# A change to a kernel

A Trainium2 kernel in Tile for eight cores. Each change is traced through the code before it is run; then its result is given, and at the end why.

## The inputs

From the reference program:

~~~python
D_MODEL = 2048
BATCH = 1
SEQ = 256
DEPTH = 2
N_EVEN = (DEPTH + 1) // 2
N_ODD = DEPTH // 2
A_KEY = 128
A_VAL = 128
A_HEADS = D_MODEL // A_VAL
A_KDIM = A_HEADS * A_KEY
A_WIDTH = A_HEADS * A_VAL
A_CHUNK = 64
A_F_MIN = 1e-6
B_HEAD_DIM = 64
B_WIDTH = D_MODEL
B_HEADS = B_WIDTH // B_HEAD_DIM
B_GROUPS = 4
B_STATE = 128
B_CONV = 4
B_CHUNK = 128
B_CONV_CH = B_WIDTH + 2 * B_GROUPS * B_STATE
EVEN_IN_SIZES = (A_KDIM, A_KDIM, A_WIDTH, A_WIDTH, B_WIDTH, B_CONV_CH, B_HEADS)
EVEN_IN = sum(EVEN_IN_SIZES)
EVEN_MIX = A_WIDTH + B_WIDTH
C_WIDTH = D_MODEL
C_KERNEL = 31
FFN_HIDDEN = -(-8 * D_MODEL // (3 * 256)) * 256
RMS_EPS = 1e-6
LN_EPS = 1e-5
kernel_name = 'hgrn2_mamba2_conformer_hybrid'
~~~

The reference program's inputs, by name, type and shape, before any split over the cores:

~~~text
x: bfloat16 [1, 256, 2048]
mix_pre_g: bfloat16 [2, 2048]
mix_post_g: bfloat16 [2, 2048]
ffn_pre_g: bfloat16 [2, 2048]
ffn_post_g: bfloat16 [2, 2048]
hgrn_lb_logits: bfloat16 [1, 2048]
even_w_in: bfloat16 [1, 2048, 13344]
hgrn_norm_g: bfloat16 [1, 2048]
ssd_conv_w: bfloat16 [1, 4, 3072]
ssd_conv_b: bfloat16 [1, 3072]
ssd_dt_bias: bfloat16 [1, 32]
ssd_a_log: bfloat16 [1, 32]
ssd_d: bfloat16 [1, 32]
ssd_norm_g: bfloat16 [1, 2048]
even_w_out: bfloat16 [1, 4096, 2048]
conf_w1: bfloat16 [1, 2048, 4096]
conf_b1: bfloat16 [1, 4096]
conf_dw_w: bfloat16 [1, 31, 2048]
conf_dw_b: bfloat16 [1, 2048]
conf_ln_g: bfloat16 [1, 2048]
conf_ln_b: bfloat16 [1, 2048]
conf_w2: bfloat16 [1, 2048, 2048]
conf_b2: bfloat16 [1, 2048]
ffn_w_gate: bfloat16 [2, 2048, 5632]
ffn_w_up: bfloat16 [2, 2048, 5632]
ffn_w_down: bfloat16 [2, 5632, 2048]
~~~

## The kernel

This version passes the check below.

~~~python
import numpy as np
import ml_dtypes
import concourse.bass as bass
from concourse import mybir
BF = mybir.dt.bfloat16
F32 = mybir.dt.float32
I32 = mybir.dt.int32
I16 = mybir.dt.int16
ALU = mybir.AluOpType
ACT = mybir.ActivationFunctionType
GROUPS = [list(range(8))]
ALL8 = ("core_a", "core_b", "hbm")
LEVELS = (4, 8, 16, 32, 64, 128)
def input_shard_spec():
    return {
        "ffn_w_gate": (None, None, ALL8),
        "ffn_w_up": (None, None, ALL8),
        "ffn_w_down": (None, ALL8, None),
        "conf_w2": (None, ALL8, None),
        "conf_dw_w": (None, None, ALL8),
        "conf_dw_b": (None, ALL8),
        "conf_ln_g": (None, ALL8),
        "conf_ln_b": (None, ALL8),
        "hgrn_norm_g": (None, ALL8),
        "ssd_norm_g": (None, ALL8),
        "ssd_dt_bias": (None, ALL8),
        "ssd_a_log": (None, ALL8),
        "ssd_d": (None, ALL8),
    }
def const_table():
    cols = {}
    parts = []
    at = 0
    def put(name, arr):
        nonlocal at
        cols[name] = (at, arr.shape[1])
        parts.append(arr.astype(np.float32).astype(ml_dtypes.bfloat16))
        at += arr.shape[1]
    i = np.arange(128)
    s, t = i[:, None], i[None, :]
    put("ident", (s == t))
    put("tri", (s <= t))
    put("sel", (s % 16 == i[None, :16]))
    put("m4", (s // 4 == t // 4) & (s <= t))
    for b in LEVELS[1:]:
        put("m%d" % b, (s // b == t // b) & (s % b < b // 2) & (t % b >= b // 2))
    return np.ascontiguousarray(np.concatenate(parts, axis=1)), cols
def kernel(tc, ins, outs):
    nc = tc.nc
    out = outs[0]
    ins = {n: v[tuple([slice(None)] * len(v.shape))] for n, v in ins.items()}
    pid = nc.partition_id()
    ctab, ccol = const_table()
    cdram = nc.inline_tensor(ctab, name="ctab")
    pair = np.zeros((8, 8), np.float32)
    for c in range(8):
        pair[c, (c // 2) * 2:(c // 2) * 2 + 2] = 1.0 / 512
    pdram = nc.inline_tensor(pair, name="pairtab")
    from contextlib import ExitStack
    es = ExitStack()
    with es:
        cp = es.enter_context(tc.sbuf_pool(name="const", bufs=1))
        wp = es.enter_context(tc.sbuf_pool(name="weights", bufs=13))
        ap_ = es.enter_context(tc.sbuf_pool(name="acts", bufs=1))
        st = es.enter_context(tc.sbuf_pool(name="small", bufs=2))
        pm = es.enter_context(tc.psum_pool(name="pmm", bufs=5))
        ps = es.enter_context(tc.psum_pool(name="psm", bufs=3))
        V, S, G, T, SY = nc.vector, nc.scalar, nc.gpsimd, nc.tensor, nc.sync
        def mmt(name="mm"):
            return pm.tile([128, 512], F32, name=name, tag="mm")
        def smt(name="sm"):
            return ps.tile([128, 512], F32, name=name, tag="sm")
        def wtile():
            return wp.tile([128, 4096], BF, name="w", tag="w")
        def rsqrt(dst, ms, n, eps, scale=1.0):
            x = st.tile([128, n], F32, name="rx_x", tag="rs_x%d" % n)
            S.activation(x[:], ms, ACT.Ln, bias=eps_ap[eps], scale=scale)
            S.activation(dst, x[:], ACT.Exp, scale=-0.5)
        eps_ap = {}
        for e_ in (1e-6, 1e-5):
            t_ = cp.tile([128, 1], F32, name="eps%d" % len(eps_ap))
            V.memset(t_[:], e_)
            eps_ap[e_] = t_[:]
        S.preload_act_table_set("natural_log_exp_and_others")
        def scratch(dtype, sizes):
            w = wtile()[:]
            if dtype == F32:
                w = w.bitcast(F32)
            o, at = [], 0
            for n in sizes:
                o.append(w[:, at:at + n])
                at += n
            return o
        xt = wtile()[:].rearrange("p (a d) -> p a d", a=2)
        xv = ins["x"][0].rearrange("(a p) d -> p a d", p=128)
        for a in range(2):
            SY.dma_start(out=xt[:, a, :], in_=xv[:, a, :])
        cst = cp.tile([128, ctab.shape[1]], BF, name="cst")
        S.dma_start(out=cst[:], in_=cdram[:, :])
        def C(name):
            a, n = ccol[name]
            return cst[:, a:a + n]
        stA = cp.tile([128, 128], BF, name="stA")
        for i, nm in enumerate(("mix_pre_g", "mix_post_g", "ffn_pre_g", "ffn_post_g")):
            S.dma_start(out=stA[32 * i:32 * i + 32, :], in_=ins[nm].rearrange("l (k p) -> (l k) p", p=128))
        w_in = ins["even_w_in"][0].rearrange("(k p) c -> p k c", p=128)
        def load_in(base, width, step=None):
            w = wtile()
            v = w[:].rearrange("p (k c) -> p k c", k=16)
            for k in range(0, 16, 8):
                SY.dma_start(out=v[:, k:k + 8, :width], in_=w_in[:, k:k + 8, bass.ds(base + pid * (step or width), width)])
            return v
        wf = load_in(2048, 256)
        wdt = cp.tile([128, 16, 4], BF, name="wdt")
        SY.dma_start(out=wdt[:], in_=w_in[:, :, bass.ds(13312 + pid * 4, 4)])
        wq = load_in(0, 256)
        wbc = wtile()[:].rearrange("p (k c) -> p k c", k=16)
        for j in range(2):
            SY.dma_start(out=wbc[:, :, j * 128:(j + 1) * 128], in_=w_in[:, :, bass.ds(12288 + 512 * j + (pid // 2) * 128, 128)])
        wxs = load_in(10240, 256)
        dtb = cp.tile([128, 4], BF, name="dtb")
        G.dma_start(out=dtb[:], in_=ins["ssd_dt_bias"].broadcast_to([128, 4]))
        alog = cp.tile([128, 4], BF, name="alog")
        G.dma_start(out=alog[:], in_=ins["ssd_a_log"].broadcast_to([128, 4]))
        dsk = cp.tile([128, 4], BF, name="dsk")
        G.dma_start(out=dsk[:], in_=ins["ssd_d"].broadcast_to([128, 4]))
        stC = cp.tile([5, 512], BF, name="stC")
        for r_, n_, nm in ((0, 4, "ssd_conv_w"), (4, 1, "ssd_conv_b")):
            src = ins[nm][0] if n_ == 4 else ins[nm]
            G.dma_start(out=stC[r_:r_ + n_, 0:256], in_=src[:, bass.ds(pid * 256, 256)])
            G.dma_start(out=stC[r_:r_ + n_, 256:384], in_=src[:, bass.ds(2048 + (pid // 2) * 128, 128)])
            G.dma_start(out=stC[r_:r_ + n_, 384:512], in_=src[:, bass.ds(2560 + (pid // 2) * 128, 128)])
        stB = cp.tile([128, 128], BF, name="stB")
        V.memset(stB[:], 0.0)
        rows = {}
        r_at = 0
        def prow(name, ap, n):
            nonlocal r_at
            rows[name] = r_at
            G.dma_start(out=stB[r_at:r_at + n, :], in_=ap)
            r_at += n
        prow("ag", ins["hgrn_norm_g"].rearrange("a (c p) -> (a c) p", p=128), 2)
        prow("bg", ins["ssd_norm_g"].rearrange("a (c p) -> (a c) p", p=128), 2)
        prow("b1a", ins["conf_b1"][0:1, bass.ds(pid * 256, 256)].rearrange("a (c p) -> (a c) p", p=128), 2)
        prow("b1g", ins["conf_b1"][0:1, bass.ds(2048 + pid * 256, 256)].rearrange("a (c p) -> (a c) p", p=128), 2)
        prow("lng", ins["conf_ln_g"].rearrange("a (c p) -> (a c) p", p=128), 2)
        prow("lnb", ins["conf_ln_b"].rearrange("a (c p) -> (a c) p", p=128), 2)
        prow("b2", ins["conf_b2"].rearrange("a (c p) -> (a c) p", p=128), 16)
        prow("dw", ins["conf_dw_w"][0].rearrange("k (c p) -> (k c) p", p=128), 62)
        assert r_at <= 128, r_at
        dwb = cp.tile([1, 256], BF, name="dwb")
        G.dma_start(out=dwb[:], in_=ins["conf_dw_b"])
        psel = cp.tile([128, 8], F32, name="psel")
        G.dma_start(out=psel[:], in_=pdram[bass.ds(pid, 1), :].broadcast_to([128, 8]))
        xo = wtile()[0:32, 0:2048]
        for a in range(2):
            G.dma_start(out=xo[16 * a:16 * a + 16, :], in_=ins["x"][0, bass.ds(pid * 16 + 128 * a, 16), :])
        wv = load_in(4096, 256)
        wz = load_in(8192, 256)
        wgt = load_in(6144, 256)
        wo_d = ins["even_w_out"][0]
        wo = []
        for j in range(2):
            w = wtile()[:].rearrange("p (k c) -> p k c", k=2)
            SY.dma_start(out=w, in_=wo_d[bass.ds(2048 * j + pid * 256, 256), :].rearrange("(k p) c -> p k c", p=128))
            wo.append(w)
        def load_ffn(l):
            g = ins["ffn_w_gate"][l].rearrange("(k p) c -> p k c", p=128)
            u = ins["ffn_w_up"][l].rearrange("(k p) c -> p k c", p=128)
            gu = []
            for j in range(2):
                pr = []
                for src in (g, u):
                    w = wtile()[:].rearrange("p (k c) -> p k c", k=16)
                    SY.dma_start(out=w, in_=src[:, :, j * 256:(j + 1) * 256])
                    pr.append(w)
                for c in range(2):
                    gu.append((pr[0][:, :, c * 128:(c + 1) * 128], pr[1][:, :, c * 128:(c + 1) * 128]))
            w = wtile()[:].rearrange("p (k c) -> p k c", k=16)
            SY.dma_start(out=w[:, :, 0:128], in_=g[:, :, 512:640])
            SY.dma_start(out=w[:, :, 128:256], in_=u[:, :, 512:640])
            gu.append((w[:, :, 0:128], w[:, :, 128:256]))
            w = wtile()[:].rearrange("p (k c) -> p k c", k=16)
            SY.dma_start(out=w[:, :, 0:64], in_=g[:, :, 640:704])
            SY.dma_start(out=w[:, :, 64:128], in_=u[:, :, 640:704])
            gu.append((w[:, :, 0:128], None))
            dn = []
            d = ins["ffn_w_down"][l]
            for j in range(2):
                w = wtile()[:].rearrange("p (k c) -> p k c", k=2)
                SY.dma_start(out=w, in_=d[j * 256:(j + 1) * 256, :].rearrange("(k p) c -> p k c", p=128))
                dn += [w[:, 0, :], w[:, 1, :]]
            w = wtile()[:].rearrange("p (k c) -> p k c", k=2)
            SY.dma_start(out=w[:, 0, :], in_=d[512:640, :])
            SY.dma_start(out=w[0:64, 1, :], in_=d[640:704, :])
            dn += [w[:, 0, :], w[0:64, 1, :]]
            return gu, dn
        idb = C("ident")
        selb = C("sel")
        trif = cp.tile([128, 128], F32, name="trif")
        V.tensor_copy(trif[:], C("tri"))
        onesM = cp.tile([128, 128], BF, name="onesM")
        V.memset(onesM[:], 1.0 / 2048)
        ones1 = cp.tile([128, 128], F32, name="ones1")
        V.memset(ones1[:], 1.0)
        onesb = cp.tile([1, 128], BF, name="onesb")
        V.memset(onesb[:], 1.0)
        u0T = wtile()[:].rearrange("p (k t) -> p k t", k=16)
        ss0 = st.tile([128, 2], F32, name="ss0")
        junk = ap_.tile([128, 2048], BF, name="junk", tag="rx", bufs=2)
        S.activation(junk[:], xt[:, 0, :], ACT.Square, accum_out=ss0[:, 0:1])
        junk2 = ap_.tile([128, 2048], BF, name="junk2", tag="rx", bufs=2)
        V.scalar_tensor_tensor(junk2[:], xt[:, 1, :], 1.0, xt[:, 1, :], ALU.mult, ALU.mult, accum_out=ss0[:, 1:2])
        pA = cp.tile([128, 128], F32, name="pA")
        pB = cp.tile([128, 128], F32, name="pB")
        def param_transpose(src, dst):
            tp = ps.tile([128, 128], BF, name="tpp", tag="sm")
            T.transpose(tp[:], src[:], idb[:])
            V.tensor_copy(dst[:], tp[:])
        param_transpose(stA, pA)
        r0 = st.tile([128, 2], F32, name="r0")
        xsc = []
        for a in range(2):
            rsqrt(r0[:, a:a + 1], ss0[:, a:a + 1], 1, 1e-6, scale=1.0 / 2048)
            xs_ = ap_.tile([128, 2048], BF, name="xscaled", tag="ut", bufs=2)
            V.tensor_scalar(xs_[:], xt[:, a, :], r0[:, a:a + 1], None, ALU.mult)
            xsc.append(xs_)
        for q in range(4):
            tp = pm.tile([128, 4, 256], BF, name="tp", tag="mm")
            for a in range(2):
                for k in range(4):
                    T.transpose(tp[:, k, a * 128:(a + 1) * 128], xsc[a][:, (q * 4 + k) * 128:(q * 4 + k + 1) * 128], idb[:])
            for k in range(4):
                kt = q * 4 + k
                if k % 2 == 0:
                    V.tensor_scalar(u0T[:, kt, :], tp[:, k, :], pA[:, kt:kt + 1], None, ALU.mult)
                else:
                    S.activation(u0T[:, kt, :], tp[:, k, :], ACT.Copy, scale=pA[:, kt:kt + 1])
        pC = cp.tile([128, 4, 5], F32, name="pC")
        tp = ps.tile([128, 4, 6], BF, name="tpp", tag="sm")
        for c in range(4):
            T.transpose(tp[:, c, 0:5], stC[:, c * 128:(c + 1) * 128], idb[0:5, 0:5])
        V.tensor_copy(pC[:], tp[:, :, 0:5])
        def gvec(which, l):
            return pA[:, which * 32 + l * 16:which * 32 + l * 16 + 16]
        def pcol(name, c=0):
            return pB[:, rows[name] + c:rows[name] + c + 1]
        cdiag = cp.tile([128, 16, 128], BF, name="cdiag")
        for k in range(4):
            for c in range(4):
                V.tensor_scalar(cdiag[:, c * 4 + k, :], idb[:], pC[:, c, k:k + 1], None, ALU.mult)
        def proj_cm(dst, w, c):
            for k in range(16):
                T.matmul(dst, lhsT=w[:, k, c * 128:(c + 1) * 128], rhs=u0T[:, k, :], start=(k == 0), stop=(k == 15))
        act_order = tc.manual_schedule(engines={mybir.EngineType.Activation})
        act_order.__enter__()
        pf = mmt("pf")
        pf2 = mmt("pf2")
        for k in range(16):
            for c, p_ in ((0, pf), (1, pf2)):
                T.matmul(p_[:, 0:256], lhsT=wf[:, k, c * 128:(c + 1) * 128], rhs=u0T[:, k, :], start=(k == 0), stop=(k == 15))
        pdt = smt("pdt")
        for a in range(2):
            for k in range(16):
                T.matmul(pdt[:, a * 4:a * 4 + 4], lhsT=u0T[:, k, a * 128:(a + 1) * 128], rhs=wdt[:, k, :], start=(k == 0), stop=(k == 15))
        pq = mmt("pq")
        for c in range(2):
            proj_cm(pq[:, c * 256:(c + 1) * 256], wq, c)
        fc, ef, nl, B = scratch(F32, [512] * 4)
        for c, p_ in ((0, pf), (1, pf2)):
            V.tensor_scalar(fc[:, c * 256:(c + 1) * 256], p_[:, 0:256], -30.0, None, ALU.max)
        S.activation(ef, fc, ACT.Exp, scale=-1.0)
        S.activation(nl, ef, ACT.Ln, bias=1.0)
        FLOOR = 13.815510557964274
        kk = ap_.tile([128, 512], BF, name="kk")
        V.tensor_tensor(fc, fc, nl, ALU.add)
        V.tensor_scalar(nl, nl, FLOOR, None, ALU.min)
        V.tensor_tensor_scan(B, ones1[:, 0:1].broadcast_to([128, 512]), nl, 0.0, ALU.mult, ALU.add)
        dx = st.tile([128, 8], F32, name="dx")
        V.tensor_tensor(dx[:].rearrange("p (a h) -> p a h", a=2), pdt[:, 0:8].rearrange("p (a h) -> p a h", a=2),
                        dtb[:].unsqueeze(1).broadcast_to([128, 2, 4]), ALU.add)
        dabs = st.tile([128, 8], F32, name="dabs")
        V.scalar_tensor_tensor(dabs[:], dx[:], -1.0, dx[:], ALU.mult, ALU.min)
        S.activation(dabs[:], dabs[:], ACT.Exp)
        S.activation(dabs[:], dabs[:], ACT.Ln, bias=1.0)
        aexp = st.tile([128, 4], F32, name="aexp")
        S.activation(aexp[:], alog[:], ACT.Exp)
        S.activation(kk[:], fc, ACT.Exp, scale=-1.0)
        dt = cp.tile([128, 2, 4], F32, name="dt")
        V.scalar_tensor_tensor(dt[:].rearrange("p a h -> p (a h)"), dx[:], 0.0, dabs[:], ALU.max, ALU.add)
        da = cp.tile([128, 2, 4], F32, name="da")
        V.tensor_tensor(da[:], dt[:], aexp[:].unsqueeze(1).broadcast_to([128, 2, 4]), ALU.mult)
        E = {}
        Es = scratch(BF, [512] * 8)
        Dl = ap_.tile([128, 512], F32, name="Dl", tag="Dl", bufs=2)
        Bv = B.rearrange("p (b m) -> p b m", m=4)
        V.tensor_tensor(Dl[:].rearrange("p (b m) -> p b m", m=4), Bv, Bv[:, :, 1:2].broadcast_to([128, 128, 4]), ALU.subtract)
        for nm, sc in (("q4", -1.0), ("k4", 1.0)):
            E[nm] = Es.pop()
            S.activation(E[nm], Dl[:], ACT.Exp, scale=sc)
        for n_, b in enumerate(LEVELS[1:] + (256,)):
            m = b // 2
            Dl = ap_.tile([128, 512], F32, name="Dl", tag="Dl", bufs=2)
            Bv = B.rearrange("p (b h m) -> p b h m", h=2, m=m)
            Dv = Dl[:].rearrange("p (b h m) -> p b h m", h=2, m=m)
            ref = Bv[:, :, 0, m - 1:m].broadcast_to([128, 512 // b, m])
            G.tensor_tensor(Dv[:, :, 0, :], Bv[:, :, 0, :], ref, ALU.subtract)
            V.tensor_tensor(Dv[:, :, 1, :], ref, Bv[:, :, 1, :], ALU.subtract)
            E[b] = Es.pop()
            S.activation(E[b], Dl[:], ACT.Exp)
        pcs = smt("pcs")
        T.matmul(pcs[:, 0:4], lhsT=trif[:], rhs=da[:, 0, :], start=True, stop=True)
        T.matmul(pcs[:, 4:8], lhsT=ones1[:, 0:128], rhs=da[:, 0, :], start=True, stop=False)
        T.matmul(pcs[:, 4:8], lhsT=trif[:], rhs=da[:, 1, :], start=False, stop=True)
        csT = cp.tile([128, 2, 4], F32, name="csT")
        V.tensor_copy(csT[:].rearrange("p a h -> p (a h)"), pcs[:, 0:8])
        L, Gm, XQ, XK = scratch(BF, [1536, 1536, 512, 512])
        L = L.rearrange("p (h c) -> p h c", h=4)
        Gm = Gm.rearrange("p (h c) -> p h c", h=4)
        for hd in range(4):
            pd = smt("pd")
            l0 = da[:, 0, hd:hd + 1].broadcast_to([128, 128])
            l1 = da[:, 1, hd:hd + 1].broadcast_to([128, 128])
            T.matmul(pd[:, 0:128], lhsT=l0, rhs=trif[:], start=True, stop=True)
            T.matmul(pd[:, 128:256], lhsT=l0, rhs=ones1[:, 0:128], start=True, stop=False)
            T.matmul(pd[:, 128:256], lhsT=l1, rhs=trif[:], start=False, stop=True)
            Dm = st.tile([128, 512], F32, name="Dm", tag="hb")
            V.tensor_scalar(Dm[:, 0:256], pd[:, 0:256], csT[:, 0, hd:hd + 1], 0.0, ALU.subtract, ALU.max)
            V.tensor_scalar(Dm[:, 256:384], pd[:, 128:256], csT[:, 1, hd:hd + 1], 0.0, ALU.subtract, ALU.max)
            S.activation(L[:, hd, :], Dm[:, 0:384], ACT.Exp, scale=-1.0)
        S.preload_act_table_set("silu_and_others")
        qs = ap_.tile([128, 512], BF, name="qs")
        S.activation(qs[:], pq[:], ACT.Silu)
        Sd = ap_.tile([128, 2, 2, 128], BF, name="Sd")
        S01 = ap_.tile([128, 2, 128], BF, name="S01")
        def score_level(b):
            if b == 4:
                V.tensor_tensor(XQ, qs[:], E["q4"], ALU.mult)
                V.tensor_tensor(XK, kk[:], E["k4"], ALU.mult)
                xk, xq = XK, XQ
            else:
                m = b // 2
                X = ap_.tile([128, 512], BF, name="X", tag="X", bufs=2)
                vw = lambda t_: t_.rearrange("p (b h m) -> p b h m", h=2, m=m)
                V.tensor_tensor(vw(X[:])[:, :, 0, :], vw(kk[:])[:, :, 0, :], vw(E[b])[:, :, 0, :], ALU.mult)
                V.tensor_tensor(vw(X[:])[:, :, 1, :], vw(qs[:])[:, :, 1, :], vw(E[b])[:, :, 1, :], ALU.mult)
                xk = xq = X[:]
            psS = smt("psS")
            if b == 256:
                for hd in range(2):
                    T.matmul(psS[:, hd * 128:(hd + 1) * 128], lhsT=xk[:, hd * 256:hd * 256 + 128], rhs=xq[:, hd * 256 + 128:hd * 256 + 256], start=True, stop=True)
                V.tensor_copy(S01[:].rearrange("p h t -> p (h t)"), psS[:, 0:256])
                return
            for j in range(4):
                T.matmul(psS[:, j * 128:(j + 1) * 128], lhsT=xk[:, j * 128:(j + 1) * 128], rhs=xq[:, j * 128:(j + 1) * 128], start=True, stop=True)
            msk = C("m%d" % b).unsqueeze(1).broadcast_to([128, 4, 128])
            Sdv = Sd[:].rearrange("p h a t -> p (h a) t")
            pv3 = psS[:].rearrange("p (j t) -> p j t", j=4)
            if b == 4:
                V.tensor_tensor(Sdv, pv3, msk, ALU.mult)
            else:
                V.copy_predicated(Sdv, msk.bitcast(I16), pv3)
        xpad = ap_.tile([128, 4, 259], BF, name="xpad")
        V.memset(xpad[:, :, 0:3], 0.0)
        xbc = ap_.tile([128, 4, 256], BF, name="xbc")
        def conv_pair(w, base):
            px = mmt("px")
            for c in range(2):
                proj_cm(px[:, c * 256:(c + 1) * 256], w, c)
            V.tensor_copy(xpad[:, base:base + 2, 3:259], px[:].rearrange("p (c t) -> p c t", c=2))
            for c in range(base, base + 2):
                pc = smt("pc")
                for k in range(4):
                    T.matmul(pc[:, 0:256], lhsT=cdiag[:, c * 4 + k, :], rhs=xpad[:, c, k:k + 256], start=(k == 0), stop=(k == 3))
                S.activation(xbc[:, c, :], pc[:, 0:256], ACT.Silu, bias=pC[:, c, 4:5])
        score_level(4)
        score_level(8)
        conv_pair(wbc, 2)
        for b in LEVELS[2:] + (256,):
            score_level(b)
        conv_pair(wxs, 0)
        vtok = ap_.tile([128, 2, 256], BF, name="vtok")
        zs = ap_.tile([128, 2, 256], BF, name="zs")
        gs = ap_.tile([128, 2, 256], BF, name="gs")
        def proj_tm(w):
            p_ = mmt("ptm")
            for a in range(2):
                for k in range(16):
                    T.matmul(p_[:, a * 256:(a + 1) * 256], lhsT=u0T[:, k, a * 128:(a + 1) * 128], rhs=w[:, k, :], start=(k == 0), stop=(k == 15))
            return p_
        BT, CT = xbc[:, 2, :], xbc[:, 3, :]
        pcb = smt("pcb")
        T.matmul(pcb[:, 0:256], lhsT=BT[:, 0:128], rhs=CT, start=True, stop=True)
        T.matmul(pcb[:, 256:384], lhsT=BT[:, 128:256], rhs=CT[:, 128:256], start=True, stop=True)
        CB = ap_.tile([128, 384], BF, name="CB")
        V.tensor_tensor(CB[:, 0:128], pcb[:, 0:128], C("tri"), ALU.mult)
        V.tensor_copy(CB[:, 128:256], pcb[:, 128:256])
        V.tensor_tensor(CB[:, 256:384], pcb[:, 256:384], C("tri"), ALU.mult)
        V.tensor_tensor(Gm[:], L[:], CB[:].unsqueeze(1).broadcast_to([128, 4, 384]), ALU.mult)
        yz, osb, xx = scratch(F32, [512, 512, 1024])
        yz = yz.rearrange("p (a c) -> p a c", a=2)
        osb = osb.rearrange("p (a c) -> p a c", a=2)
        xx = xx.bitcast(BF)
        mixT = xx[:, 0:1024].rearrange("p (c t) -> p c t", c=4)
        xtok = xx[:, 1024:1536].rearrange("p (a c) -> p a c", a=2)
        xdt = xx[:, 1536:2048].rearrange("p (a c) -> p a c", a=2)
        for a in range(2):
            tpx = ps.tile([128, 2, 128], BF, name="tpx", tag="sm")
            for c in range(2):
                T.transpose(tpx[:, c, :], xbc[:, c, a * 128:(a + 1) * 128], idb[:])
            V.tensor_copy(xtok[:, a, :], tpx[:].rearrange("p c t -> p (c t)"))
            V.tensor_tensor(xdt[:, a, :].rearrange("p (h c) -> p h c", h=4), xtok[:, a, :].rearrange("p (h c) -> p h c", h=4),
                            dt[:, a, :].unsqueeze(2).broadcast_to([128, 4, 64]), ALU.mult)
        pv = proj_tm(wv)
        V.tensor_copy(vtok[:].rearrange("p a c -> p (a c)"), pv[:])
        pz = proj_tm(wz)
        S.activation(zs[:].rearrange("p a c -> p (a c)"), pz[:], ACT.Silu)
        pg = proj_tm(wgt)
        S.activation(gs[:].rearrange("p a c -> p (a c)"), pg[:], ACT.Silu)
        S.preload_act_table_set("natural_log_exp_and_others")
        act_order.__exit__(None, None, None)
        yss = cp.tile([128, 2], F32, name="yss")
        for a in range(2):
            py = smt("py")
            for hd in range(4):
                o_ = py[:, hd * 64:(hd + 1) * 64]
                if a == 0:
                    T.matmul(o_, lhsT=Gm[:, hd, 0:128], rhs=xdt[:, 0, hd * 64:(hd + 1) * 64], start=True, stop=True)
                else:
                    T.matmul(o_, lhsT=Gm[:, hd, 128:256], rhs=xdt[:, 0, hd * 64:(hd + 1) * 64], start=True, stop=False)
                    T.matmul(o_, lhsT=Gm[:, hd, 256:384], rhs=xdt[:, 1, hd * 64:(hd + 1) * 64], start=False, stop=True)
            yd = st.tile([128, 256], F32, name="yd")
            V.tensor_tensor(yd[:].rearrange("p (h c) -> p h c", h=4), xtok[:, a, :].rearrange("p (h c) -> p h c", h=4),
                            dsk[:].unsqueeze(2).broadcast_to([128, 4, 64]), ALU.mult)
            V.tensor_tensor(yd[:], yd[:], py[:, 0:256], ALU.add)
            V.tensor_tensor(yz[:, a, :], yd[:], zs[:, a, :], ALU.mult)
            jk = st.tile([128, 256], BF, name="jk")
            S.activation(jk[:], yz[:, a, :], ACT.Square, accum_out=yss[:, a:a + 1])
        yall = cp.tile([128, 8, 2], F32, name="yall")
        def gather(dst, src, pattern="R p f -> S p R f"):
            with tc.collective(replica_groups=GROUPS, shared_outs=[dst], sems=1) as cc:
                (recv,) = cc.sems
                inc = cc.remote_dma_broadcast_einops(dst, src, remote_sem=recv, repeat=pattern)
                cc.wait_inc(recv, inc, acquire=[dst])
        gather(yall[:], yss[:])
        yms = st.tile([128, 2], F32, name="yms")
        ysel = st.tile([128, 8, 2], F32, name="ysel")
        V.tensor_tensor(ysel[:], yall[:], psel[:].unsqueeze(2).broadcast_to([128, 8, 2]), ALU.mult)
        V.tensor_reduce(yms[:], ysel[:].rearrange("p r a -> p a r"), mybir.AxisListType.X, ALU.add)
        yr = st.tile([128, 2], F32, name="yr")
        rsqrt(yr[:], yms[:], 2, 1e-6)
        def out_rows(lhs_of, rhs_list, nk, half, evac=("v", "s")):
            snd = ap_.tile([128, 2048], BF, name="snd", tag="snd", bufs=2)
            for n in range(4):
                po = mmt("po")
                for k in range(nk):
                    T.matmul(po[:], lhsT=lhs_of(k), rhs=rhs_list[k][:, n * 512:(n + 1) * 512], start=(k == 0), stop=(k == nk - 1))
                if n % 2:
                    V.tensor_copy(snd[:, n * 512:(n + 1) * 512], po[:])
                else:
                    S.copy(snd[:, n * 512:(n + 1) * 512], po[:])
            return snd
        def exchange(snd, half, l, which_post, which_pre, l_pre, bias=None, final=False):
            rx = ap_.tile([128, 2048], BF, name="rx", tag="rx", bufs=2)
            with tc.collective(replica_groups=GROUPS, shared_outs=[rx[:]], sems=1) as cc:
                (recv,) = cc.sems
                inc = cc.remote_dma_broadcast_einops(rx[:], snd[:], remote_sem=recv, rearrange="R (S p) f -> S (R p) f")
                cc.wait_inc(recv, inc, acquire=[rx[:]])
            mt = ps.tile([128, 16, 16], F32, name="mt", tag="sm")
            for k in range(16):
                T.matmul(mt[:, k, :], lhsT=rx[:, k * 128:(k + 1) * 128], rhs=selb[:], start=True, stop=True)
            m = mt[:]
            if bias is not None:
                mb = st.tile([128, 16, 16], F32, name="mb")
                V.tensor_tensor(mb[:], mt[:], bias.unsqueeze(2).broadcast_to([128, 16, 16]), ALU.add)
                m = mb[:]
            def meansq(src):
                sq = st.tile([128, 16, 16], BF, name="sq")
                S.activation(sq[:], src, ACT.Square)
                ssp = ps.tile([128, 16], F32, name="ssp", tag="sm")
                for k in range(16):
                    T.matmul(ssp[:], lhsT=onesM[:], rhs=sq[:, k, :], start=(k == 0), stop=(k == 15))
                return ssp
            def bc(r):
                return r[:].unsqueeze(1).broadcast_to([128, 16, 16])
            ssp = meansq(m)
            t1 = st.tile([128, 16, 16], F32, name="t1")
            V.tensor_tensor(t1[:], m, gvec(which_post, l).unsqueeze(2).broadcast_to([128, 16, 16]), ALU.mult)
            r = st.tile([128, 16], F32, name="rr")
            rsqrt(r[:], ssp[:], 16, 1e-6)
            V.tensor_tensor(t1[:], t1[:], bc(r), ALU.mult)
            hh = h[:, half, :, :]
            V.tensor_tensor(hh, hh, t1[:], ALU.add)
            u = st.tile([128, 16, 16], BF, name="u")
            if final:
                V.tensor_copy(u[:], hh)
            else:
                ssp = meansq(hh)
                hg = st.tile([128, 16, 16], F32, name="hg")
                V.tensor_tensor(hg[:], hh, gvec(which_pre, l_pre).unsqueeze(2).broadcast_to([128, 16, 16]), ALU.mult)
                r2 = st.tile([128, 16], F32, name="rr2")
                rsqrt(r2[:], ssp[:], 16, 1e-6)
                V.tensor_tensor(u[:], hg[:], bc(r2), ALU.mult)
            ut = ap_.tile([128, 8, 256], BF, name="ut", tag="ut", bufs=2)
            gather(ut[:], u[:].rearrange("p k t -> p (k t)"))
            return ut[:].rearrange("p r (k t) -> p r k t", k=16)
        h = cp.tile([128, 2, 16, 16], F32, name="h")
        tp = ps.tile([128, 16, 32], BF, name="tph", tag="sm")
        for k in range(16):
            T.transpose(tp[:, k, :], xo[:, k * 128:(k + 1) * 128], idb[0:32, 0:32])
        for a in range(2):
            V.tensor_copy(h[:, a, :, :], tp[:, :, a * 16:(a + 1) * 16])
        param_transpose(stB, pB)
        ddiag = cp.tile([128, 62, 128], BF, name="ddiag")
        def build_ddiag(lo, hi):
            for i in range(lo, hi):
                V.tensor_scalar(ddiag[:, i, :], idb[:], pB[:, rows["dw"] + i:rows["dw"] + i + 1], None, ALU.mult)
        uts = [None, None]
        oss = cp.tile([128, 4], F32, name="oss")
        onr = st.tile([128, 4], F32, name="onr")
        for a in range(2):
            po = smt("poh")
            for hd in range(2):
                o_ = po[:, hd * 128:(hd + 1) * 128]
                if a == 0:
                    T.matmul(o_, lhsT=Sd[:, hd, 0, :], rhs=vtok[:, 0, hd * 128:(hd + 1) * 128], start=True, stop=True)
                else:
                    T.matmul(o_, lhsT=S01[:, hd, :], rhs=vtok[:, 0, hd * 128:(hd + 1) * 128], start=True, stop=False)
                    T.matmul(o_, lhsT=Sd[:, hd, 1, :], rhs=vtok[:, 1, hd * 128:(hd + 1) * 128], start=False, stop=True)
            for hd in range(2):
                jk = st.tile([128, 128], BF, name="jk2")
                S.activation(jk[:], po[:, hd * 128:(hd + 1) * 128], ACT.Square, accum_out=oss[:, a * 2 + hd:a * 2 + hd + 1])
            V.tensor_copy(osb[:, a, :], po[:, 0:256])
        rsqrt(onr[:], oss[:], 4, 1e-6, scale=1.0 / 128)
        for a in range(2):
            on = st.tile([128, 512], BF, name="on")
            V.tensor_copy(on[:, 256:512], yz[:, a, :])
            for hd in range(2):
                V.scalar_tensor_tensor(on[:, hd * 128:(hd + 1) * 128], osb[:, a, hd * 128:(hd + 1) * 128], onr[:, a * 2 + hd:a * 2 + hd + 1],
                                       gs[:, a, hd * 128:(hd + 1) * 128], ALU.mult, ALU.mult)
            tpo = ps.tile([128, 4, 128], BF, name="tpo", tag="sm")
            for c in (2, 3, 0, 1):
                T.transpose(tpo[:, c, :], on[:, c * 128:(c + 1) * 128], idb[:])
                V.tensor_scalar(mixT[:, c, a * 128:(a + 1) * 128], tpo[:, c, :], pcol("ag" if c < 2 else "bg", c % 2), None, ALU.mult)
        for a in range(2):
            snd = ap_.tile([128, 2048], BF, name="snd", tag="snd", bufs=2)
            for n in range(4):
                cols = slice(n * 512, (n + 1) * 512)
                pb_, pa_ = mmt("pwb"), mmt("pwa")
                for j, p_ in ((1, pb_), (0, pa_)):
                    for k in range(2):
                        T.matmul(p_[:], lhsT=mixT[:, 2 * j + k, a * 128:(a + 1) * 128], rhs=wo[j][:, k, cols], start=(k == 0), stop=(k == 1))
                hb = st.tile([128, 512], F32, name="hb", tag="hb")
                S.activation(hb[:], pb_[:], ACT.Copy, scale=yr[:, a:a + 1])
                V.tensor_tensor(snd[:, cols], hb[:], pa_[:], ALU.add)
            uts[a] = exchange(snd, a, 0, 1, 2, 0)
        def sigmoid(t, x):
            S.activation(t, x, ACT.Exp, scale=-1.0)
            S.activation(t, t, ACT.Ln, bias=1.0)
            S.activation(t, t, ACT.Exp, scale=-1.0)
        def ffn(half, ut, gu, dn):
            hT = ap_.tile([128, 6, 128], BF, name="hT", tag="hT", bufs=2)
            for j in range(6):
                wg, wu = gu[j]
                pg_ = mmt("pgu")
                for i, w in enumerate((wg, wu)):
                    if w is None:
                        continue
                    for k in range(16):
                        T.matmul(pg_[:, i * 128:(i + 1) * 128], lhsT=w[:, k, :], rhs=ut[:, :, k, :], start=(k == 0), stop=(k == 15))
                n = 128 if j < 5 else 64
                up = pg_[:, 128:256] if j < 5 else pg_[64:128, 0:128]
                gc = st.tile([128, 128], F32, name="gc")
                V.tensor_scalar(gc[0:n, :], pg_[0:n, 0:128], -40.0, None, ALU.max)
                sg = st.tile([128, 128], F32, name="sg")
                sigmoid(sg[0:n, :], gc[0:n, :])
                V.tensor_tensor(gc[0:n, :], gc[0:n, :], up, ALU.mult)
                V.tensor_tensor(hT[0:n, j, :], gc[0:n, :], sg[0:n, :], ALU.mult)
            return out_rows(lambda k: hT[:, k, :] if k < 5 else hT[0:64, 5, :], dn, 6, half)
        gu, dn = load_ffn(0)
        for a in range(2):
            snd = ffn(a, uts[a], gu, dn)
            uts[a] = exchange(snd, a, 0, 3, 0, 1)
            build_ddiag(31 * a, 31 * a + 31)
        w1d = ins["conf_w1"][0].rearrange("(k p) c -> p k c", p=128)
        w1 = []
        for j in range(2):
            w = wtile()[:].rearrange("p (k c) -> p k c", k=16)
            SY.dma_start(out=w, in_=w1d[:, :, bass.ds(2048 * j + pid * 256, 256)])
            w1.append(w)
        w2 = wtile()[:].rearrange("p (k c) -> p k c", k=2)
        SY.dma_start(out=w2, in_=ins["conf_w2"][0].rearrange("(k p) c -> p k c", p=128))
        gu1, dn1 = load_ffn(1)
        cpad = ap_.tile([128, 2, 286], BF, name="cpad")
        V.memset(cpad[:, :, 0:30], 0.0)
        lst = cp.tile([128, 2, 2], F32, name="lst")
        lall = cp.tile([128, 2, 8, 2], F32, name="lall")
        for a in range(2):
            ut = uts[a]
            for c in range(2):
                pw = mmt("pw1")
                for j in range(2):
                    for k in range(16):
                        T.matmul(pw[:, j * 128:(j + 1) * 128], lhsT=w1[j][:, k, c * 128:(c + 1) * 128], rhs=ut[:, :, k, :], start=(k == 0), stop=(k == 15))
                th = st.tile([128, 128], F32, name="th")
                V.tensor_scalar(th[:], pw[:, 128:256], pcol("b1g", c), -40.0, ALU.add, ALU.max)
                sigmoid(th[:], th[:])
                V.scalar_tensor_tensor(cpad[:, c, 30 + a * 128:30 + (a + 1) * 128], pw[:, 0:128], pcol("b1a", c), th[:], ALU.add, ALU.mult)
            pcv = smt("pcv")
            for c in range(2):
                o_ = pcv[:, c * 128:(c + 1) * 128]
                T.matmul(o_, lhsT=onesb[:], rhs=dwb[:, c * 128:(c + 1) * 128], start=True, stop=False)
                for k in range(31):
                    T.matmul(o_, lhsT=cpad[:, c, a * 128 + k:a * 128 + k + 128], rhs=ddiag[:, k * 2 + c, :], start=False, stop=(k == 30))
            y = st.tile([128, 256], F32, name="yc")
            S.activation(y[:], pcv[:, 0:256], ACT.Identity, accum_out=lst[:, a, 0:1])
            jk = st.tile([128, 256], BF, name="jk")
            S.activation(jk[:], pcv[:, 0:256], ACT.Square, accum_out=lst[:, a, 1:2])
            gather(lall[:, a, :, :], lst[:, a, :])
            ls = st.tile([128, 2], F32, name="ls")
            V.tensor_reduce(ls[:], lall[:, a, :, :].rearrange("p r s -> p s r"), mybir.AxisListType.X, ALU.add)
            V.tensor_scalar(ls[:], ls[:], 1.0 / 2048, None, ALU.mult)
            var = st.tile([128, 1], F32, name="var")
            V.tensor_tensor(var[:], ls[:, 0:1], ls[:, 0:1], ALU.mult)
            V.tensor_tensor(var[:], ls[:, 1:2], var[:], ALU.subtract)
            V.tensor_scalar(var[:], var[:], 0.0, None, ALU.max)
            lr = st.tile([128, 1], F32, name="lr")
            rsqrt(lr[:], var[:], 1, 1e-5)
            yn = st.tile([128, 256], BF, name="yn")
            V.tensor_scalar(yn[:], y[:], ls[:, 0:1], lr[:], ALU.subtract, ALU.mult)
            tpc = ps.tile([128, 2, 128], BF, name="tpc", tag="sm")
            cT = st.tile([128, 2, 128], BF, name="cT")
            for c in range(2):
                T.transpose(tpc[:, c, :], yn[:, c * 128:(c + 1) * 128], idb[:])
                lx = st.tile([128, 128], F32, name="lx")
                V.tensor_scalar(lx[:], tpc[:, c, :], pcol("lng", c), pcol("lnb", c), ALU.mult, ALU.add)
                lc = st.tile([128, 128], F32, name="lc")
                V.tensor_scalar(lc[:], lx[:], -40.0, None, ALU.max)
                sigmoid(lc[:], lc[:])
                V.tensor_tensor(cT[:, c, :], lx[:], lc[:], ALU.mult)
            snd = out_rows(lambda k: cT[:, k, :], [w2[:, 0, :], w2[:, 1, :]], 2, a)
            uts[a] = exchange(snd, a, 1, 1, 2, 1, bias=pB[:, rows["b2"]:rows["b2"] + 16])
        for a in range(2):
            snd = ffn(a, uts[a], gu1, dn1)
            hf = exchange(snd, a, 1, 3, None, None, final=True)
            fin = ap_.tile([128, 2048], BF, name="fin", tag="snd", bufs=2)
            hc = wtile()[:, 0:2048].rearrange("p (k r t) -> p k r t", k=16, r=8)
            V.tensor_copy(hc[:, 0:8].rearrange("p k r t -> p r k t"), hf[:, :, 0:8, :])
            G.tensor_copy(hc[:, 8:16].rearrange("p k r t -> p r k t"), hf[:, :, 8:16, :])
            hcf = hc[:].rearrange("p k r t -> p k (r t)")
            for q in range(2):
                tpf = pm.tile([128, 8, 128], BF, name="tpf", tag="mm")
                for k in range(8):
                    T.transpose(tpf[:, k, :], hcf[:, q * 8 + k, :], idb[:])
                if q:
                    V.tensor_copy(fin[:, q * 1024:(q + 1) * 1024], tpf[:].rearrange("p k t -> p (k t)"))
                else:
                    S.copy(fin[:, q * 1024:(q + 1) * 1024], tpf[:].rearrange("p k t -> p (k t)"))
            SY.dma_start(out=out[0, a * 128:(a + 1) * 128, :], in_=fin[:])
~~~

## The check

Each version is built for the chip and then run in the instruction-level simulator with its race detector on. The run must end, and the outputs must be finite and agree with the reference within bounds. A version can fail by a data race, a semaphore race, a deadlock, NaN or inf, wrong values, a read of memory that it has not written, or a refusal by the build. The simulator fills memory that was never written with NaN and refuses most reads of bytes that still belong to an earlier tile. Tile gives a tile its slot at its first write; tiles of one tag take their slots in the order in which the code first writes them, while other ready work may be reordered; a deadlock over slots is found when the kernel is built.

## Change 1, to the kernel above

~~~diff
--- before.py
+++ after.py
@@ -167,34 +167,69 @@
         def load_ffn(l):
             g = ins["ffn_w_gate"][l].rearrange("(k p) c -> p k c", p=128)
             u = ins["ffn_w_up"][l].rearrange("(k p) c -> p k c", p=128)
-            gu = []
-            for j in range(2):
-                pr = []
-                for src in (g, u):
+            d = ins["ffn_w_down"][l]
+            gu, dn = [], []
+            def pair(j):
+                def go():
+                    pr, dm = [], []
+                    for src in (g, u):
+                        w = wtile()[:].rearrange("p (k c) -> p k c", k=16)
+                        dm.append(SY.dma_start(out=w, in_=src[:, :, j * 256:(j + 1) * 256]))
+                        pr.append(w)
+                    for c in range(2):
+                        gu.append((pr[0][:, :, c * 128:(c + 1) * 128], pr[1][:, :, c * 128:(c + 1) * 128]))
+                    return dm
+                return go
+            def last():
+                w = wtile()[:].rearrange("p (k c) -> p k c", k=16)
+                dm = [SY.dma_start(out=w[:, :, 0:128], in_=g[:, :, 512:640]),
+                      SY.dma_start(out=w[:, :, 128:256], in_=u[:, :, 512:640])]
+                gu.append((w[:, :, 0:128], w[:, :, 128:256]))
+                w = wtile()[:].rearrange("p (k c) -> p k c", k=16)
+                dm += [SY.dma_start(out=w[:, :, 0:64], in_=g[:, :, 640:704]),
+                       SY.dma_start(out=w[:, :, 64:128], in_=u[:, :, 640:704])]
+                gu.append((w[:, :, 0:128], None))
+                return dm
+            def down(j):
+                def go():
+                    w = wtile()[:].rearrange("p (k c) -> p k c", k=2)
+                    if j < 2:
+                        dm = [SY.dma_start(out=w, in_=d[j * 256:(j + 1) * 256, :].rearrange("(k p) c -> p k c", p=128))]
+                        dn.extend([w[:, 0, :], w[:, 1, :]])
+                    else:
+                        dm = [SY.dma_start(out=w[:, 0, :], in_=d[512:640, :]),
+                              SY.dma_start(out=w[0:64, 1, :], in_=d[640:704, :])]
+                        dn.extend([w[:, 0, :], w[0:64, 1, :]])
+                    return dm
+                return go
+            pending.extend([pair(0), pair(1), last, down(0), down(1), down(2)])
+            return gu, dn
+        def load_conf():
+            w1, w2 = [], []
+            w1d = ins["conf_w1"][0].rearrange("(k p) c -> p k c", p=128)
+            def first():
+                dm = []
+                for j in range(2):
                     w = wtile()[:].rearrange("p (k c) -> p k c", k=16)
-                    SY.dma_start(out=w, in_=src[:, :, j * 256:(j + 1) * 256])
-                    pr.append(w)
-                for c in range(2):
-                    gu.append((pr[0][:, :, c * 128:(c + 1) * 128], pr[1][:, :, c * 128:(c + 1) * 128]))
-            w = wtile()[:].rearrange("p (k c) -> p k c", k=16)
-            SY.dma_start(out=w[:, :, 0:128], in_=g[:, :, 512:640])
-            SY.dma_start(out=w[:, :, 128:256], in_=u[:, :, 512:640])
-            gu.append((w[:, :, 0:128], w[:, :, 128:256]))
-            w = wtile()[:].rearrange("p (k c) -> p k c", k=16)
-            SY.dma_start(out=w[:, :, 0:64], in_=g[:, :, 640:704])
-            SY.dma_start(out=w[:, :, 64:128], in_=u[:, :, 640:704])
-            gu.append((w[:, :, 0:128], None))
-            dn = []
-            d = ins["ffn_w_down"][l]
-            for j in range(2):
+                    dm.append(SY.dma_start(out=w, in_=w1d[:, :, bass.ds(2048 * j + pid * 256, 256)]))
+                    w1.append(w)
+                return dm
+            def second():
                 w = wtile()[:].rearrange("p (k c) -> p k c", k=2)
-                SY.dma_start(out=w, in_=d[j * 256:(j + 1) * 256, :].rearrange("(k p) c -> p k c", p=128))
-                dn += [w[:, 0, :], w[:, 1, :]]
-            w = wtile()[:].rearrange("p (k c) -> p k c", k=2)
-            SY.dma_start(out=w[:, 0, :], in_=d[512:640, :])
-            SY.dma_start(out=w[0:64, 1, :], in_=d[640:704, :])
-            dn += [w[:, 0, :], w[0:64, 1, :]]
-            return gu, dn
+                w2.extend([w[:, 0, :], w[:, 1, :]])
+                return [SY.dma_start(out=w, in_=ins["conf_w2"][0].rearrange("(k p) c -> p k c", p=128))]
+            pending.extend([first, second])
+            return w1, w2
+        pending = []
+        SYNC = mybir.DependencyInfo(mybir.DependencyClass.Sync, mybir.DependencyReason.SCHED_ONLY)
+        def issue(n, gate=None):
+            for _ in range(n):
+                for dm in pending.pop(0)():
+                    if gate is not None:
+                        tc.add_manual_dep(dm.ins, gate.ins.name, SYNC, reason="load window")
+        gu, dn = load_ffn(0)
+        w1, w2 = load_conf()
+        gu1, dn1 = load_ffn(1)
         idb = C("ident")
         selb = C("sel")
         trif = cp.tile([128, 128], F32, name="trif")
@@ -460,7 +495,7 @@
                 else:
                     S.copy(snd[:, n * 512:(n + 1) * 512], po[:])
             return snd
-        def exchange(snd, half, l, which_post, which_pre, l_pre, bias=None, final=False):
+        def exchange(snd, half, l, which_post, which_pre, l_pre, bias=None, final=False, loads=0):
             rx = ap_.tile([128, 2048], BF, name="rx", tag="rx", bufs=2)
             with tc.collective(replica_groups=GROUPS, shared_outs=[rx[:]], sems=1) as cc:
                 (recv,) = cc.sems
@@ -468,7 +503,8 @@
                 cc.wait_inc(recv, inc, acquire=[rx[:]])
             mt = ps.tile([128, 16, 16], F32, name="mt", tag="sm")
             for k in range(16):
-                T.matmul(mt[:, k, :], lhsT=rx[:, k * 128:(k + 1) * 128], rhs=selb[:], start=True, stop=True)
+                mm = T.matmul(mt[:, k, :], lhsT=rx[:, k * 128:(k + 1) * 128], rhs=selb[:], start=True, stop=True)
+            issue(loads, mm)
             m = mt[:]
             if bias is not None:
                 mb = st.tile([128, 16, 16], F32, name="mb")
@@ -515,6 +551,7 @@
         def build_ddiag(lo, hi):
             for i in range(lo, hi):
                 V.tensor_scalar(ddiag[:, i, :], idb[:], pB[:, rows["dw"] + i:rows["dw"] + i + 1], None, ALU.mult)
+        issue(3)
         uts = [None, None]
         oss = cp.tile([128, 4], F32, name="oss")
         onr = st.tile([128, 4], F32, name="onr")
@@ -553,12 +590,12 @@
                 hb = st.tile([128, 512], F32, name="hb", tag="hb")
                 S.activation(hb[:], pb_[:], ACT.Copy, scale=yr[:, a:a + 1])
                 V.tensor_tensor(snd[:, cols], hb[:], pa_[:], ALU.add)
-            uts[a] = exchange(snd, a, 0, 1, 2, 0)
+            uts[a] = exchange(snd, a, 0, 1, 2, 0, loads=(2, 1)[a])
         def sigmoid(t, x):
             S.activation(t, x, ACT.Exp, scale=-1.0)
             S.activation(t, t, ACT.Ln, bias=1.0)
             S.activation(t, t, ACT.Exp, scale=-1.0)
-        def ffn(half, ut, gu, dn):
+        def ffn(half, ut, gu, dn, loads=()):
             hT = ap_.tile([128, 6, 128], BF, name="hT", tag="hT", bufs=2)
             for j in range(6):
                 wg, wu = gu[j]
@@ -567,7 +604,9 @@
                     if w is None:
                         continue
                     for k in range(16):
-                        T.matmul(pg_[:, i * 128:(i + 1) * 128], lhsT=w[:, k, :], rhs=ut[:, :, k, :], start=(k == 0), stop=(k == 15))
+                        mm = T.matmul(pg_[:, i * 128:(i + 1) * 128], lhsT=w[:, k, :], rhs=ut[:, :, k, :], start=(k == 0), stop=(k == 15))
+                if j < len(loads):
+                    issue(loads[j], mm)
                 n = 128 if j < 5 else 64
                 up = pg_[:, 128:256] if j < 5 else pg_[64:128, 0:128]
                 gc = st.tile([128, 128], F32, name="gc")
@@ -577,20 +616,10 @@
                 V.tensor_tensor(gc[0:n, :], gc[0:n, :], up, ALU.mult)
                 V.tensor_tensor(hT[0:n, j, :], gc[0:n, :], sg[0:n, :], ALU.mult)
             return out_rows(lambda k: hT[:, k, :] if k < 5 else hT[0:64, 5, :], dn, 6, half)
-        gu, dn = load_ffn(0)
-        for a in range(2):
-            snd = ffn(a, uts[a], gu, dn)
-            uts[a] = exchange(snd, a, 0, 3, 0, 1)
+        for a in range(2):
+            snd = ffn(a, uts[a], gu, dn, loads=((0, 1, 0, 1), (0, 0, 0, 0, 1))[a])
+            uts[a] = exchange(snd, a, 0, 3, 0, 1, loads=(0, 1)[a])
             build_ddiag(31 * a, 31 * a + 31)
-        w1d = ins["conf_w1"][0].rearrange("(k p) c -> p k c", p=128)
-        w1 = []
-        for j in range(2):
-            w = wtile()[:].rearrange("p (k c) -> p k c", k=16)
-            SY.dma_start(out=w, in_=w1d[:, :, bass.ds(2048 * j + pid * 256, 256)])
-            w1.append(w)
-        w2 = wtile()[:].rearrange("p (k c) -> p k c", k=2)
-        SY.dma_start(out=w2, in_=ins["conf_w2"][0].rearrange("(k p) c -> p k c", p=128))
-        gu1, dn1 = load_ffn(1)
         cpad = ap_.tile([128, 2, 286], BF, name="cpad")
         V.memset(cpad[:, :, 0:30], 0.0)
         lst = cp.tile([128, 2, 2], F32, name="lst")
@@ -638,8 +667,8 @@
                 V.tensor_scalar(lc[:], lx[:], -40.0, None, ALU.max)
                 sigmoid(lc[:], lc[:])
                 V.tensor_tensor(cT[:, c, :], lx[:], lc[:], ALU.mult)
-            snd = out_rows(lambda k: cT[:, k, :], [w2[:, 0, :], w2[:, 1, :]], 2, a)
-            uts[a] = exchange(snd, a, 1, 1, 2, 1, bias=pB[:, rows["b2"]:rows["b2"] + 16])
+            snd = out_rows(lambda k: cT[:, k, :], w2, 2, a)
+            uts[a] = exchange(snd, a, 1, 1, 2, 1, bias=pB[:, rows["b2"]:rows["b2"] + 16], loads=2)
         for a in range(2):
             snd = ffn(a, uts[a], gu1, dn1)
             hf = exchange(snd, a, 1, 3, None, None, final=True)
~~~

### Trace

1. The hunks, in order.
 - Hunk 1 rewrites `load_ffn` into closures (`pair`, `last`, `down`) that go on a list `pending`. It adds `load_conf`, `SYNC` and `issue`, and calls `load_ffn(0)`, `load_conf()`, `load_ffn(1)` early. It touches pool tag "w" (13 slots of 4096 bf16).
 - Hunks 2 and 3 give `exchange` a `loads` argument, keep the last `mt` matmul as `mm`, and call `issue(loads, mm)`.
 - Hunk 4 adds `issue(3)` ahead of `uts`.
 - Hunk 5 gives the first exchanges loads 2 and 1.
 - Hunks 6 and 7 give `ffn` a per-j `loads`, gated on the last matmul of that j.
 - Hunk 8 removes the old eager loads and sets the loads of the first FFN and its exchanges.
 - Hunk 9 passes `w2` as a list and sets `loads=2` on the conformer exchanges.

2. Names first. Does `pending` exist when it is extended? `pending = []` stands before `gu, dn = load_ffn(0)`, and the closure looks the name up at call time. `def pair(j)` is local to `load_ffn`, so the numpy `pair` of the outer function is untouched, and `pdram` was made from it earlier. `d`, `g`, `u` belong to each call of `load_ffn`, so layer 1's closures keep layer 1's arrays; `j` is a parameter of `pair` and of `down`. No late binding goes wrong.

3. Count of entries. `load_ffn(0)` queues 6, `load_conf` 2, `load_ffn(1)` 6: 14. Taken: `issue(3)`; exchanges 2 and 1; `ffn` a=0 loads (0,1,0,1), so 2; a=1 loads (0,0,0,0,1), so 1; the exchanges after it (0,1), so 1; the conformer exchanges 2 and 2. The sum is 3+3+2+1+1+4 = 14. No pop meets an empty list and nothing stays unloaded.

4. Are the lists filled before they are indexed?
 - `issue(3)` runs `pair(0)`, `pair(1)`, `last`, so `gu` has 6 entries in the old order.
 - `down(0)`, `down(1)` come in exchange a=0 and `down(2)` in exchange a=1, all before `ffn(0, ...)`; `dn` then holds 6.
 - `ffn` a=0 issues `first` after j=1 (`w1`, two entries) and `second` after j=3 (`w2`, two entries); the conformer comes later.
 - `ffn` a=1 issues layer 1's `pair(0)` after j=4, its exchange `pair(1)`, conformer a=0 `last` and `down(0)`, a=1 `down(1)` and `down(2)`. The final loop starts after that with `gu1` and `dn1` at 6 each.

 Every list is complete at its first use.

5. Contents. `last` writes columns 0:64 and 64:128 of its second tile and the reader takes `w[:, :, 0:128]`. `down(2)` writes `w[0:64, 1, :]` and `out_rows` reads `dn[5]` with `hT[0:64, 5, :]`. `w2.extend([w[:, 0, :], w[:, 1, :]])` makes views before the DMA is traced, but `out_rows` reads them much later in the trace, so the read-after-write dependency is recorded. Shapes match the former slices, and no byte is read unwritten.

6. Slots of tag "w". The first writes number xt 1, wf 2, wq 3, wbc 4, wxs 5, xo 6, wv 7, wz 8, wgt 9, wo 10 and 11, u0T 12, the scratch of `fc` 13, of `Es` 14, of `L` 15, of `yz` 16. The new loads follow from 17 in the same order as before: layer 0 nine tiles, w1 two, w2 one, layer 1 nine, then hc twice. Does any new tile need a slot whose last reader comes later in the code?
 - At `issue(3)` the tiles with readers still ahead are wo (2) and the yz scratch: 3. `xo` was last read by the transposes into `tph`, `u0T` by `proj_tm`, `L`/`Gm` by the `py` matmuls. Six more make 9.
 - Exchange a=0: 9+2 = 11. wo and mixT are still needed for a=1, which is counted.
 - Exchange a=1: the wo matmuls of a=1 lie before it, so only layer 0's 9 remain.
 - `ffn` a=0, j=1: 9+2 = 11; j=3: 12, under 13.
 - `ffn` a=1, j=4: layer 0's four gate/up pair tiles were last read at j=3. Remaining are 2 last + 3 down + 3 conformer = 8; two more make 10.
 - Its exchange: layer 0 is finished; 3+2+2 = 7.
 - Conformer a=0: 7+3 = 10. a=1: `out_rows` has already read w2, so w1 and w2 are done; 7+2 = 9.
 - Final loop: 9 plus one hc is 10, then 11 at most.

 The peak is 12 of 13, and every tile that must leave has its last accessor earlier in the code.

7. Can the gates form a cycle? `tc.add_manual_dep(dm.ins, gate.ins.name, SYNC, ...)` makes a load wait for a matmul. The gate is always traced before the load, and no gate reads the tile the load fills: the exchange gates read `rx` and `selb`, the `ffn` gates read earlier `gu` tiles and `ut`. With a=0, j=1 the gate needs `gu[1]`, from `pair(0)`, ungated. With a=1, j=4 it needs `gu[4]`, from `last`, also ungated. Had the arguments meant the reverse direction, a load would precede an earlier matmul; the `from_inst`, `to_inst.name` order matches an edge drawn from the later instruction to the earlier one, as `issue_after` draws its edges.

8. Does a gated load hold up something on the SP queue that a gate needs? Ungated layer 0 gate/up loads precede the gated ones. The down loads wait on the exchange matmul, which needs `rx` from the peers; the peers' sends come from the same program and need wo and mixT, and the loads behind both are older. Should collective work share this queue, the instructions the gate depends on are ordered before the gate, hence before the load. All eight cores run one order, so no cross-core circle appears.

9. Are the overwrites safe? A load into a reused slot is a DMA write after PE reads. The Trainium skill's page on DMA says ordering comes only from a semaphore wait, which the issuing engine makes before issue. The tile release depends on all accessors and yields that wait; the manual edge adds a wait and removes none. The new edge is of class Sync, from an engine matmul, whose increment fires at completion by the PSUM page. No hazard is left unordered.

10. Neighbours. The `mm =` assignments change no operand. In `ffn` at j=1, `mm` is the last `wu` matmul; at j=4 `w` is not None; j=5 is never in `loads`. PSUM tags and banks are unchanged. `build_ddiag` is unmoved. `DependencyReason.SCHED_ONLY` appears nowhere else in the printed code, so its acceptance rests on the library.

11. Weighing. No fault was found. The riskiest access is layer 1's `pair(0)`, loaded at a=1, j=4 into slots that may still feed the first FFN; it closes because its slots have their last readers at j≤3 or earlier, with 10 of 13 held. The leftover risk is a builder complaint about the manual Sync edge, or a scheduling cycle out of sight. The forecast is that this version passes.

Verdict before the run: it passes the check (chance of passing: 83 in 100).

### Result

The version passed the check.

## Why change 1 passed

A near version deadlocked:

~~~text
concourse.bass_interp.DeadlockException: Deadlock detected!
Tile w_197 (needed by I-198, InstDMACopy from kernel.py::177) is waiting for a slot of tag 'w' (without tag= or offset=, a tile's tag is its name) of pool 'weights' (bufs=13); all of that tag's slots are held by w_134, w_139, w_142, w_145, w_175, w_178, w_181, w_184, w_187, w_189, w_191, w_193, w_195.
If the tiles on a line above must be live at the same time, raise bufs= for their tag or give some of them another tag.
Core 0, ins I-200, InstDMACopy from kernel.py::185 deadlocked waiting for instruction I-198, InstDMACopy from kernel.py::177 to start in instruction I-200
[cut]
~~~

From that version to this one:

~~~diff
--- before.py
+++ after.py
@@ -231,5 +231,4 @@
         w1, w2 = load_conf()
         gu1, dn1 = load_ffn(1)
-        issue(3)
         idb = C("ident")
         selb = C("sel")
@@ -553,4 +552,5 @@
             for i in range(lo, hi):
                 V.tensor_scalar(ddiag[:, i, :], idb[:], pB[:, rows["dw"] + i:rows["dw"] + i + 1], None, ALU.mult)
+        issue(3)
         uts = [None, None]
         oss = cp.tile([128, 4], F32, name="oss")
~~~

The place most likely to break is the early loading of layer 0. Tiles of tag "w" take slots in the code's order of first writes, and a slot returns only after its tile's last reader.

In the near version `issue(3)` stood directly after `gu1, dn1 = load_ffn(1)`, ahead of `u0T` and its writes. Eleven tiles were already first written: xt, wf, wq, wbc, wxs, xo, wv, wz, wgt and two of `wo`. Releasing xt leaves ten. Three layer-0 tiles fill 13 slots, and the fourth has none. The message agrees: 13 holders and w_197 waiting; counted from the diff, line 177 is the DMA of `pair` and line 185 the first DMA of `last`, which queues right behind it, so w_197 is the second tile of `pair(1)` and the last three holders are the loads before it. Slots such as wf's are freed only by projections that read `u0T`, and `u0T` stands behind the loads in slot order. That is the cycle, found in the build.

Here `issue(3)` stands just before `uts = [None, None]`, after `u0T`, all four scratches and the last readers of every scratch but the yz one. Only two `wo` tiles and the yz scratch still have readers ahead: 3 + 6 = 9 of 13. Later batches peak at 12, after j=3 of the first `ffn`. The rule comes from the stated tag order and the message.

On a chip. No chip run of this version is shown, and a pass in the simulator leaves that open.

The trace in hindsight. Step 6 decided it, by numbering the new loads "from 17", behind `u0T` and the scratches, and counting later readers.

Step 1 is false at "Hunk 9 passes `w2` as a list": the diff has eight hunks. The `loads` argument of `ffn` comes in the fifth and its gate in the sixth; removing the eager loads is the seventh, and `w2` the eighth.

Step 6 is false at "2 last + 3 down + 3 conformer = 8": after j=4 the first tile of `last` has no reader ahead, so 1 + 3 + 3 = 7, and 9 with the two loads. Step 11 repeats the "10 of 13". The peak of 12 stands, and it falls at j=3, so the tightest load is `second`.

Step 9 is too narrow at "a DMA write after PE reads": tag "w" also holds the scratches, which VectorE and GpSimd read, and a load may take their slots. Its conclusion stands, since the release depends on all accessors.

Steps 7, 8 and 10 rested partly on guesses about edge direction, the collectives' queue and `SCHED_ONLY`; the pass settles that the build accepts them, without a cycle.

To carry over. When prefetches move earlier in a pool with one shared tag, count at the new place the tiles whose readers are still ahead, and check that no reader needed to free a slot depends on a tile of that tag first written later.
